# A change to a kernel

A Trainium2 kernel in raw Bass. Each change is traced through the code before it is run; then its result is given, and at the end why.

## The inputs

From the reference program:

~~~python
D_MODEL = 1024
BATCH = 1
SEQ = 2048
DEPTH = 1
DEC_BATCH = 1
DEC_SEQ = 64
PAST_LEN = 512
CHUNK = 64
GLA_HEADS = 4
GLA_DK = 64
GLA_DV = 128
GLA_GATE_RANK = 16
GLA_TAU = 16.0
GLA_W = GLA_HEADS * GLA_DV
GLA_KW = GLA_HEADS * GLA_DK
SB_HEADS = 4
SB_DH = 64
SB_W = SB_HEADS * SB_DH
SB_QBLOCK = 128
SB_KBLOCK = 128
CONV_CH = 256
CONV_W = 3
MIX_W = GLA_W + SB_W + CONV_CH
D_FF = 4 * D_MODEL
LN_EPS = 1e-5
DEEPNORM_ALPHA = (2 * DEPTH) ** 0.25
DEEPNORM_BETA = (8 * DEPTH) ** -0.25
SPLITS = (GLA_KW, GLA_KW, GLA_W, GLA_W, GLA_GATE_RANK, SB_W, SB_W, SB_W, CONV_CH, CONV_CH, CONV_CH)
N_IN = GLA_KW * 2 + GLA_W * 2 + GLA_GATE_RANK + SB_W * 3 + CONV_CH * 3
kernel_name = "hymba_gla_stickbreak_shortconv_deepnorm_step"
_drawn_inputs = setup_inputs
def setup_inputs(seed: int = 0) -> dict:
    key = jax.random.key(seed)
    ks = jax.random.split(key, 24)
    def nrm(k, shape, s=1.0):
        return jax.random.normal(k, shape, jnp.float32) * s
    return {
        "x_prompt": nrm(ks[0], (BATCH, SEQ, D_MODEL)),
        "x_sample": nrm(ks[1], (DEC_BATCH, DEC_SEQ, D_MODEL)),
        "cache_sb_k": nrm(ks[2], (DEPTH, DEC_BATCH, PAST_LEN, SB_HEADS, SB_DH)),
        "cache_sb_v": nrm(ks[3], (DEPTH, DEC_BATCH, PAST_LEN, SB_HEADS, SB_DH)),
        "state_gla": nrm(ks[4], (DEPTH, DEC_BATCH, GLA_HEADS, GLA_DK, GLA_DV), 2.0),
        "state_conv": nrm(ks[5], (DEPTH, DEC_BATCH, CONV_W - 1, CONV_CH)),
        "ln_in_g": 1.0 + nrm(ks[6], (D_MODEL,), 0.02),
        "ln_in_b": nrm(ks[7], (D_MODEL,), 0.02),
        "w_in": nrm(ks[8], (DEPTH, D_MODEL, N_IN), D_MODEL ** -0.5),
        "w_gate_up": nrm(ks[9], (DEPTH, GLA_GATE_RANK, GLA_KW), GLA_GATE_RANK ** -0.5),
        "b_gate": nrm(ks[10], (DEPTH, GLA_KW), 0.02),
        "gla_norm_g": 1.0 + nrm(ks[11], (DEPTH, GLA_W), 0.02),
        "conv_w": nrm(ks[12], (DEPTH, CONV_W, CONV_CH), CONV_W ** -0.5),
        "w_out": nrm(ks[13], (DEPTH, MIX_W, D_MODEL), MIX_W ** -0.5 * DEEPNORM_BETA),
        "ln1_g": 1.0 + nrm(ks[14], (DEPTH, D_MODEL), 0.02),
        "ln1_b": nrm(ks[15], (DEPTH, D_MODEL), 0.02),
        "w_up": nrm(ks[16], (DEPTH, D_MODEL, D_FF), D_MODEL ** -0.5),
        "w_down": nrm(ks[17], (DEPTH, D_FF, D_MODEL), D_FF ** -0.5 * DEEPNORM_BETA),
        "ln2_g": 1.0 + nrm(ks[18], (DEPTH, D_MODEL), 0.02),
        "ln2_b": nrm(ks[19], (DEPTH, D_MODEL), 0.02),
    }
def setup_inputs(seed=0):
    import zlib
    import numpy as np
    out = dict(_drawn_inputs(seed))
    spreads = {}
    factors = {'cache_sb_k': 18.695,
     'b_gate': 6.314,
     'gla_norm_g': 23.69,
     'ln1_g': 2.75,
     'ln1_b': 2.758,
     'ln2_g': 8.42,
     'ln2_b': 8.247,
     'cache_sb_v': 3.32,
     'state_conv': 3.028}
    for name, (base, spread) in spreads.items():
        noise = np.random.default_rng([zlib.crc32(name.encode()), seed]).standard_normal(out[name].shape)
        drawn = base * np.exp(spread * noise) if base else spread * noise
        out[name] = __import__('jax').numpy.asarray(drawn.astype(out[name].dtype))
    for name, factor in factors.items():
        out[name] = (out[name] * factor).astype(out[name].dtype)
    return out
~~~

## The kernel

This version passes the check below. Parts that the changes do not touch are left out, as marked.

~~~python
from contextlib import ExitStack
import numpy as np
import concourse.bass as bass
import concourse.mybir as mybir
F32 = mybir.dt.float32
F32R = mybir.dt.float32r
I32 = mybir.dt.int32
ALU = mybir.AluOpType
ACT = mybir.ActivationFunctionType
P = 128
D = 1024
KT = D // P
SEQ, DEC, PAST = 2048, 64, 512
T = SEQ + DEC
D_FF = 4 * D
HEADS, DK, DV = 4, 64, 128
CHUNK = 64
RANK = 16
TAU = 16.0
SBH, SBD = 4, 64
CONV_CH = 256
LN_EPS = 1e-5
ALPHA = 2.0 ** 0.25
MASKED = -1e30
C_GQ, C_GK, C_GV, C_GR, C_GL = 0, 256, 512, 1024, 1536
C_SQ, C_SK, C_SV, C_CB, C_CC, C_CH = 1552, 1808, 2064, 2320, 2576, 2832
Z_GQ, Z_GK, Z_GR, Z_GL, Z_SQ, Z_CB, Z_CC, Z_CH, Z_ROWS = 0, 256, 512, 1024, 1040, 1296, 1552, 1808, 2064
GROUPS = [(0, 512), (512, 512), (1024, 512), (1536, 576)]
NMAX = 576
def subtiles(start, n, width):
    return [(o, min(width, n - o)) for o in range(0, n, width)]
def moving(n):
    parts = -(-n // 512)
    return [(i * (n // parts), n // parts) for i in range(parts)]
TILES = [(t, min(P, T - t)) for t in range(0, T, P)]
class Scope:
    def __init__(self, nc, tag):
        self.nc, self.tag, self.stack, self.semaphores = nc, tag, ExitStack(), []
    def __enter__(self):
        self.stack.__enter__()
        return self
    def __exit__(self, *e):
        self.stack.__exit__(*e)
        if self.semaphores:
            self.nc.clear_and_free_semaphores(self.semaphores)
            self.nc.all_engine_barrier()
    def sb(self, name, shape, dt=F32):
        return self.stack.enter_context(self.nc.sbuf_tensor(f"{self.tag}_{name}", shape, dt))
    def ps(self, name, shape):
        return self.stack.enter_context(self.nc.psum_tensor(f"{self.tag}_{name}", shape, F32))
    def sem(self, name):
        self.semaphores.append(self.nc.alloc_semaphore(f"{self.tag}_{name}"))
        return self.semaphores[-1]
    def sems(self, name, n):
        return [self.sem(f"{name}{i}") for i in range(n)]
class OutputStores:
    def __init__(self, nc):
        self.scope = Scope(nc, "stores")
        self.results = self.scope.sems("results", 4)
        self.states = self.scope.sem("states")
        self.conv_states = self.scope.sem("conv_states")
        self.rows = self.scope.sems("rows", 5)
def load_row_broadcast(eng, dst, row, sem):
    eng.dma_start(dst, row.rearrange("(o d) -> o d", o=1).to_broadcast([P, D])).then_inc(sem, 16)
def split_product(pe, out, lhs_hi, lhs_lo, rhs_hi, rhs_lo, first, last, skip=False):
    pe.matmul(out, lhs_hi, rhs_hi, start=first, stop=False, skip_group_check=skip)
    pe.matmul(out, lhs_lo, rhs_hi, start=False, stop=False, skip_group_check=skip)
    return pe.matmul(out, lhs_hi, rhs_lo, start=False, stop=last, skip_group_check=skip)
def phase_in(nc, x_tile, ln_g, ln_b, w_in, ident_in, xn_dram, zt_dram, token_stores, lasting):
    WW = 528
# ... lines 71 to 78 left out
    NCH = len(chunks)
    WSTAGE, OUTS, BANKS = 4, 4, 6
    s = Scope(nc, "p1")
    with s:
# ... lines 83 to 123 left out
        units = []
        for g, (t0, cnt) in enumerate(GROUPS):
            for c, (pieces, kind, where) in enumerate(chunks):
                gc = g * NCH + c
                width = sum(w for _, w in pieces)
                if kind == "F":
                    for m0 in range(0, width, P):
# ... lines 131 to 137 left out
        for i, u in enumerate(units):
            by_chunk.setdefault(u["gc"], []).append((i, u))
        chunk_end = {gc: us[-1][0] + 1 for gc, us in by_chunk.items()}
        order = [("norm", 0, gtiles[0][0]), ("weights", 0)]
        for i, t in enumerate(gtiles[0]):
            order += [("norm", 0, x) for x in gtiles[0][i + 1:i + 2]] + [("turn", 0, t)]
        for g in range(len(GROUPS)):
            for c in range(NCH):
# ... lines 146 to 148 left out
                ahead = [(g + 1, t) for t in gtiles[g + 1][c:c + 1]] if g + 1 < len(GROUPS) else []
                order += [("norm", *x) for x in ahead] + [("product", gc)] + [("turn", *x) for x in ahead]
        block = s.stack.enter_context(nc.Block())
        @block.sync
# ... lines 153 to 174 left out
        def n_stores(i):
            return sum(1 if units[j]["kind"] == "F" or units[j]["what"] == "gv" else 2 for j in range(i % OUTS, i + 1, OUTS))
        slot_loads = [0] * WSTAGE
        loads_by_unit = []
# ... lines 179 to 182 left out
        def _(act):
            for what, *a in order:
                if what == "norm":
# ... lines 186 to 190 left out
                    act.activation(rstd[:c, j % 2, :], mv[:c, j % 2, 1:2], ACT.Sqrt, bias=eps[:c, :]).then_inc(std_done, 1)
                elif what == "turn":
                    g, (j, o, c) = a
                    for q in range(2):
                        act.wait_ge(turned, 2 * j + q + 1)
                        if g >= 2 and q == 0:
                            act.wait_ge(unit_done, chunk_end[(g - 1) * NCH - 1])
                        act.activation(xh[:, g % 2, 4 * q:4 * q + 4, o:o + c],
                                       ps_t[:, q, :].rearrange("p (k t) -> p k t", k=4)[:, :, :c],
                                       ACT.Copy).then_inc(xhi_done, 1)
                elif what == "weights":
                    gc = a[0]
                    width = sum(w for _, w in chunks[gc % NCH][0])
                    for k in range(KT):
                        u = gc * KT + k
                        act.wait_ge(w_inn[u % WSTAGE], 16 * loads_by_unit[u])
                        if gc >= 2 and k == 0:
                            act.wait_ge(unit_done, chunk_end[gc - 2])
                        act.activation(wh[:, gc % 2, k, :width], wst[:, u % WSTAGE, :width], ACT.Copy).then_inc(whi_done, 1)
# ... lines 210 to 224 left out
            for q in range(OUTS):
                last = max(i for i in range(len(units)) if i % OUTS == q)
                act.wait_ge(out_st[q], 16 * n_stores(last))
        @block.vector
        def _(dve):
            dve.memset(eps[:], LN_EPS).then_inc(eps_set, 1)
            for what, *a in order:
                if what == "norm":
# ... lines 233 to 250 left out
                    dve.tensor_tensor(xn[:c, sl, :], xn[:c, sl, :], g_b[:c, :], ALU.mult).then_inc(scaled, 1)
                elif what == "turn":
                    g, (j, o, c) = a
                    for q in range(2):
# ... lines 255 to 258 left out
                elif what == "weights":
                    gc = a[0]
                    width = sum(w for _, w in chunks[gc % NCH][0])
                    for k in range(KT):
                        u = gc * KT + k
# ... lines 264 to 267 left out
        def _(pool):
            pool.wait_ge(rows_in, 32)
            for what, *a in order:
                if what == "norm":
                    g, (j, o, c) = a
                    pool.wait_ge(scaled, j + 1)
                    pool.tensor_tensor(xn[:c, j % 2, :], xn[:c, j % 2, :], b_b[:c, :], ALU.add).then_inc(normed, 1)
                    pool.wait_ge(normed, j + 1)
                    t = GROUPS[g][0] + o
                    pool.dma_start(xn_dram[t:t + c, :], xn[:c, j % 2, :]).then_inc(xn_out[j % 2], 16)
            for q in range(2):
                pool.wait_ge(xn_out[q], 16 * len([j for j in range(n) if j % 2 == q]))
        @block.tensor
        def _(pe):
            pe.wait_ge(ident_loaded, 16)
            for what, *a in order:
                if what == "turn":
                    g, (j, o, c) = a
                    pe.wait_ge(normed, j + 1)
# ... lines 287 to 312 left out
def phase_gla(nc, a, zt_dram, gv_dram, mixt_dram, lasting):
    GG = [(g * 512, 512) for g in range(SEQ // 512)] + [(SEQ, DEC)]
    NG = len(GG)
    NL = len(LEVELS)
    QSCALE = DK ** -0.5
    EX, VS = 3, 3
    s = Scope(nc, "p2")
    with s:
# ... lines 321 to 353 left out
        S = s.sem
# ... lines 355 to 371 left out
        def level_blocks(g):
            nt = max(1, GG[g][1] // P)
            found = [(li, list(range(nt))) for li in range(NL)]
            return found + [(NL, list(range(x, min(nt, x + 2)))) for x in range(0, nt, 2)]
        tiles, chunks, group_tiles = [], [], []
        for g, (t0, n) in enumerate(GG):
            m = min(P, n)
            group_tiles.append([])
            for i in range(max(1, n // P)):
                cs = list(range(len(chunks), len(chunks) + m // CHUNK))
                chunks += [(len(tiles), x) for x in range(m // CHUNK)]
# ... lines 383 to 402 left out
        first = [it for it, _ in ahead(0)]
        order = [("load", 0), ("load", 1), ("gate", 0), ("gate_log", 0)] + first[:-2] + [("v_in", 0), ("turn", 0), ("kv", 0)] + first[-2:]
        for g in range(NG):
            todo = ahead(g + 1) if g + 1 < NG else []
            places = 4 * len(group_tiles[g])
            share = sum(w for _, w in todo) / places
            spent, place = 0.0, 0
            def fill():
                nonlocal spent, place
                place += 1
                while todo and (spent < share * place or place == places):
                    it, w = todo.pop(0)
                    order.append(it)
                    spent += w
            for j in group_tiles[g]:
                cs, more = tiles[j][3], j + 1 < len(tiles)
                if more:
                    order.append(("v_in", j + 1))
                if j == group_tiles[g][-2:][0] and g + 2 < NG:
                    order.append(("load", g + 2))
                order += [("intra", j), ("inter", cs[0]), ("state", cs[0])]
# ... lines 424 to 428 left out
                if more:
                    order.append(("turn", j + 1))
                fill()
                order.append(("root", j))
# ... lines 433 to 436 left out
        FIRST_STREAM = len(chunks) - 1
        def before(c):
            return 2 if c == FIRST_STREAM else c % 2
# ... lines 440 to 455 left out
        last_bank = {}
        for (g, li, t), b in bank_no.items():
            last_bank[(g, li)] = max(last_bank.get((g, li), 0), 2 * (b + 1))
        lev_by_no = {n: k for k, n in lev_no.items()}
        def halves(x, g, hs, n):
            y = x[:, :, :n].rearrange("p a (b two h) -> p a b two h", two=2, h=hs)
            return y[:, :, :, 0, :], y[:, :, :, 1, :]
        block = s.stack.enter_context(nc.Block())
        def store_tile(sp, j):
            g, i, m, cs = tiles[j]
            t = GG[g][0] + i * P
            sp.wait_ge(o_gate, j + 1)
            sp.dma_start(mixt_dram[0:512, t:t + m].rearrange("(h p) t -> p h t", p=P), on[:, j % 2, :, :m]).then_inc(on_st[j % 2], 16)
# ... lines 469 to 511 left out
        def _(act):
# ... lines 513 to 515 left out
            for step, *at in order:
# ... lines 517 to 544 left out
                elif step == "silu_exp":
# ... lines 546 to 554 left out
                    act.activation(gg[:, q, :, :n], gg[:, q, :, :n], ACT.Exp, scale=-1.0).then_inc(r_inv, 1)
                elif step == "level_arg" and at[1] < NL:
                    g, li = at
                    n, x = GG[g][1], lev_no[(g, li)]
                    act.wait_ge(lev_arg, 2 * (x - g + 1))
                    act.activation(ex[:, x % EX, :, :n], ex[:, x % EX, :, :n], ACT.Exp, scale=1.0 / TAU).then_inc(lev_exp, 1)
                elif step == "turn":
                    j = at[0]
                    m = tiles[j][2]
# ... lines 564 to 584 left out
        def _(dve):
# ... lines 586 to 590 left out
            for step, *at in order:
# ... lines 592 to 619 left out
                elif step == "silu":
# ... lines 621 to 627 left out
                    last.then_inc(gg_done, 1)
                elif step == "level_arg" and at[1] < NL:
                    g, li = at
                    n, x, q = GG[g][1], lev_no[(g, li)], g % 2
# ... lines 632 to 638 left out
                    dve.tensor_tensor(e2, b2, cut, ALU.subtract).then_inc(lev_arg, 1)
                elif step == "level_mul" and at[1] < NL:
                    g, li = at
                    n, x, q = GG[g][1], lev_no[(g, li)], g % 2
# ... lines 643 to 654 left out
                elif step == "level_put":
                    g, li = at
                    n = GG[g][1]
                    if li == 0:
                        dve.wait_ge(consts_set, 5)
                    if g >= 2 and li == 0:
                        dve.wait_ge(o_mm, tiles_before[g - 1])
                    for (lj, ts) in level_blocks(g):
# ... lines 663 to 665 left out
                        for e in range(2):
                            dve.wait_ge(lev_mm, 2 * b + e + 1)
                            if li == NL and e == 0:
                                dve.wait_ge(lev_put, 2 * b)
                            if li < NL:
# ... lines 671 to 714 left out
        def _(pe):
            pe.wait_ge(consts_in, 144)
            gates_seen = tiles_seen = 0
            for step, *at in order:
# ... lines 719 to 729 left out
                elif step == "level_product":
# ... lines 731 to 735 left out
                    for (lj, ts) in level_blocks(g):
# ... lines 737 to 739 left out
                        for e in range(2):
# ... lines 741 to 754 left out
                            mm.then_inc(lev_mm, 1)
                elif step == "turn":
                    j = at[0]
                    g, i, m, cs = tiles[j]
# ... lines 759 to 820 left out
        def _(pool):
# ... lines 822 to 824 left out
            for k, (x, t, n) in enumerate(pieces):
# ... lines 826 to 846 left out
                tmp = ctmp[:, :n]
                steps = [
                    lambda: pool.tensor_scalar(y, u[:, 2:2 + n], cw[:, x, 2:3], None, ALU.mult),
                    lambda: pool.tensor_scalar(tmp, u[:, 0:n], cw[:, x, 0:1], None, ALU.mult),
# ... lines 851 to 854 left out
                ]
                for m, step in enumerate(steps):
                    step().then_inc(c_y, 1)
                    pool.wait_ge(c_y, 6 * k + m + 1)
# ... lines 859 to 866 left out
def phase_tail(nc, a, zt_dram, mixt_dram, xn_dram, ks_dram, vs_dram, k_p, v_p, k_s, v_s, y_tile, lasting):
    BF16 = mybir.dt.bfloat16
    NF = 4
    NCH = D_FF // P // NF
    WRING, WSTG, DB = 4, 2, 3
    SIG, KEEP, AW = 2, 3, 3
    SCALE = SBD ** -0.5
    KEYS = SEQ + PAST + DEC
    NG = len(GROUPS)
    s = Scope(nc, "p3")
    with s:
# ... lines 878 to 888 left out
        stats, mv = s.sb("stats", [P, 12]), s.sb("mv", [P, 2])
        veps, rstd, power = s.sb("veps", [P, 1]), s.sb("rstd", [P, 1]), s.sb("power", [P, 1])
        identb, causalb = s.sb("identb", [P, P], BF16), s.sb("causalb", [P, P], BF16)
        qraw = s.sb("qraw", [P, 2, 256])
        qh, ql = s.sb("qh", [P, 2, 256], F32R), s.sb("ql", [P, 2, 256], F32R)
        kk = s.sb("kk", [P, 2, 512], F32R)
        vv = s.sb("vv", [P, 2, 4, P], F32R)
        tg, sg = s.sb("tg", [P, SIG, 513]), s.sb("sg", [P, SIG, 512])
        zero = s.sb("zero", [P, 1])
        keep = s.sb("keep", [P, KEEP, 513])
        aw = s.sb("aw", [P, AW, 2, 512])
        ath, atl = s.sb("ath", [P, 2, 512], F32R), s.sb("atl", [P, 2, 512], F32R)
        otmp, ob = s.sb("otmp", [64, 2, 256]), s.sb("ob", [64, 2, 256])
        ps_u, ps_d = s.ps("ps_u", [P, 2, 512]), s.ps("ps_d", [P, DB, 512])
        ps_z, ps_a, ps_o = s.ps("ps_z", [P, 512]), s.ps("ps_a", [P, 512]), s.ps("ps_o", [P, 512])
        kst = hh[:].rearrange("p a b -> p (a b)")[:, 0:2048].rearrange("p (h n) -> p h n", h=SBH)
        vst = hl[:].rearrange("p a b -> p (a b)")[:, 0:2048].rearrange("p (t h d) -> p t h d", t=4, h=SBH)
        S = s.sem
        consts_in, consts_done, ones_set = S("consts_in"), S("consts_done"), S("ones_set")
        rows_in, ln_done = S("rows_in"), S("ln_done")
        w_loaded, whi_done, wlo_done = s.sems("w_loaded", WSTG), S("whi_done"), S("wlo_done")
        xn_in, y_out = s.sems("xn_in", 9), lasting.rows
        mix_in, mix_hi, mix_lo = s.sems("mix_in", 4), S("mix_hi"), S("mix_lo")
        d_mm, d_free, x_hi = S("d_mm"), S("d_free"), S("x_hi")
        up_mm, relu_done, hh_done, sq_done, hl_done = S("up_mm"), S("relu_done"), S("hh_done"), S("sq_done"), S("hl_done")
        stats_done, var_done, veps_done, rstd_done, scaled = S("stats_done"), S("var_done"), S("veps_done"), S("rstd_done"), S("scaled")
        power_set = S("power_set")
        kraw_in, vraw_in = s.sems("kraw_in", 2), s.sems("vraw_in", 2)
        kst_hi, vst_hi, kst_lo, vst_lo, prep_out = S("kst_hi"), S("vst_hi"), S("kst_lo"), S("vst_lo"), S("prep_out")
        q_in, q_hi, q_lo = s.sems("q_in", 2), S("q_hi"), S("q_lo")
        k_in, v_in = s.sems("k_in", 2), s.sems("v_in", 2)
        z_done, sig_done, scan_done, a_dve, a_pool = S("z_done"), S("sig_done"), S("scan_done"), S("a_dve"), S("a_pool")
        a_mm, a_hi, a_free, av_done = S("a_mm"), S("a_hi"), S("a_free"), S("av_done")
        o_half, o_free, o_st = S("o_half"), S("o_free"), s.sems("o_st", 2)
        gtiles, n = [], 0
        for (t0, cnt) in GROUPS:
            gtiles.append([(n + i, o, c) for i, (o, c) in enumerate(subtiles(t0, cnt, P))])
            n += len(gtiles[-1])
        heads, units, slots, items = [], [], [], []
        def add_head(h, t0, n, blocks):
            j = len(heads)
            heads.append(dict(h=h, t0=t0, n=n))
            for x, (chunk, width, tiles, widths, kbs) in enumerate(blocks):
                slot0, item0 = len(slots), len(items)
                for i in range(len(tiles)):
                    slots.append((len(units), i, None if x == 0 else units[-1]["slot0"] + i))
                for y in range(0, len(kbs), 2):
                    items.append((len(units), y, kbs[y:y + 2]))
                units.append(dict(head=j, chunk=chunk, width=width, tiles=tiles, widths=widths, diag=x == 0,
                                  slot0=slot0, slot1=len(slots), item0=item0, item1=len(items)))
            heads[j].update(slot1=len(slots), item1=len(items))
        group_heads = []
        for g in range(SEQ // 512):
            for b in range(2):
                for h in range(SBH):
                    diag = (g, 512, [(0, P), (P, P)], [P * (2 * b + 1), P * (2 * b + 2)], [(P * x, P, max(0, x - 2 * b)) for x in range(2 * b + 2)])
                    full = [(c, 512, [(0, P), (P, P)], [512, 512], [(P * x, P, 0) for x in range(4)]) for c in range(g - 1, -1, -1)]
                    add_head(h, 512 * g + 256 * b, 256, [diag] + full)
            group_heads.append(len(heads))
        for h in range(SBH):
            add_head(h, SEQ, DEC, [(5, DEC, [(0, DEC)], [DEC], [(0, DEC, 0)]),
                                   (4, PAST, [(0, DEC)], [PAST], [(P * x, P, 0) for x in range(4)])])
        group_heads[-1] = len(heads)
        due, at = [], 0.0
        for u, _, _ in items:
            at = max(units[u]["slot1"] + 1, at + 0.5)
            due.append(int(at))
        attention, head_end, periods = [], {}, []
        for n in range(due[-1] + 2):
            periods.append(len(attention))
            live = n < len(slots)
            u = slots[n][0] if live else None
            turns, weighs = [k for k in range(len(items)) if due[k] == n], [k for k in range(len(items)) if due[k] == n - 1]
            if live and n == units[u]["slot0"]:
                if u + 1 < len(units):
                    attention.append(("k_load", u + 1))
                j = units[u]["head"]
                if j + 1 < len(heads) and (u == 0 or units[u - 1]["head"] != j):
                    attention.append(("q_load", j + 1))
            if live:
                attention.append(("z", n))
            attention += [("turn", k) for k in turns[:1]] + [("weigh", k) for k in weighs]
            if live:
                attention.append(("scan", n))
            attention += [("lo", k) for k in turns[:1]]
            if live:
                attention.append(("mul", n))
                j = units[u]["head"]
                if n + 1 == heads[j]["slot1"] and j + 1 < len(heads):
                    attention.append(("q_prep", j + 1))
            for k in turns[1:]:
                attention += [("turn", k), ("lo", k)]
            for k in weighs:
                j = units[items[k][0]]["head"]
                if k + 1 == heads[j]["item1"]:
                    attention.append(("o_out", j))
                    head_end[j] = len(attention)
            for v in range(len(units)):
                if n == max(units[v]["slot1"] - 1, due[units[v - 2]["item1"] - 1] + 1 if v >= 2 else 0):
                    attention.append(("v_load", v))
        group_end = [head_end[x - 1] for x in group_heads]
        dense, wunits = [], []
        def weights(*what):
            wunits.append(what)
            return len(wunits) - 1
        def out_steps(g):
            steps = [("mix", g, k) for k in range(KT)]
            for kh in range(2):
                for h in range(2):
                    u = weights("out", kh, h, 0)
                    weights("out", kh, h, 1)
                    for ti in range(len(gtiles[g])):
                        steps.append(("out", g, kh, h, ti, u))
                        if kh == h == 1 and ti >= 1:
                            steps.append(("ln1", g, ti - 1))
            return steps
        def up(g, c, f):
            return ("up", g, c, f, weights("up", c, f))
        def down(g, c, h):
            u = weights("down", c, h, 0)
            weights("down", c, h, 1)
            return [("down", g, c, h, ti, u) for ti in range(len(gtiles[g]))]
        def ups(steps):
            return [i for i, st in enumerate(steps) if st[0] == "up"]
        dense += [("rows", 0)] + [("xn", 0, ti) for ti in range(len(gtiles[0]))] + [("mix_load", 0, k) for k in range(4)] + out_steps(0)
        dense += [("ln1", 0, len(gtiles[0]) - 1), ("pause", 12)] + [("xturn", 0, ti) for ti in range(len(gtiles[0]))]
        late = 0
        for g in range(NG):
            ffn, more = [up(g, 0, f) for f in range(NF)], len(gtiles[g + 1]) if g + 1 < NG else 0
            for c in range(NCH - 1):
                ffn += [up(g, c + 1, f) for f in range(2)]
                ffn += down(g, c, 0) + down(g, c, 1)
                if c == NCH - 2 and more:
                    ffn += [("mix_load", g + 1, k) for k in range(4)]
                ffn += [up(g, c + 1, f) for f in range(2, NF)]
            if more:
                ffn += out_steps(g + 1)
                d0, d1 = down(g, NCH - 1, 0), down(g, NCH - 1, 1)
                ffn += d0[:1] + [("ln1", g + 1, more - 1)] + d0[1:] + [("rows", 1 + g)]
                for ti in range(max(len(d1), more)):
                    ffn += d1[ti:ti + 1] + ([("xturn", g + 1, ti - 1)] if ti else [])
                ffn.append(("xturn", g + 1, more - 1))
                for ti in range(more):
                    ffn.insert(ups(ffn)[12 + ti] + 1, ("xn", g + 1, ti))
            else:
                ffn += down(g, NCH - 1, 0)
                for ti, st in enumerate(down(g, NCH - 1, 1)):
                    ffn += [st, ("ln2", g, ti), ("y", g, ti)]
            for ti in range(late):
                ffn.insert(ups(ffn)[ti + 1] + 1, ("ln2", g - 1, ti))
                ffn.insert(ups(ffn)[ti + 2] + 1, ("y", g - 1, ti))
            if late and more:
                ffn.insert(ups(ffn)[8], ("rows", NG + g))
            late = len(gtiles[g])
            dense += ffn
        cost = {"up": 5.4, "down": 2.7, "out": 2.7, "pause": 2.7}
        mixed = [i for i, st in enumerate(dense) if st[0] == "mix" and st[2] == 0]
        quiet = set()
        for g in range(1, NG):
            last = [i for i, st in enumerate(dense) if st[:2] == ("xturn", g)][-1]
            quiet |= set(range([i for i, st in enumerate(dense) if st[:4] == ("out", g, 1, 1)][0], last + 1))
        price = [0.0 if i in quiet or i >= mixed[-1] else cost.get(st[0], 0.0) * (st[1] if st[0] == "pause" else 1) for i, st in enumerate(dense)]
        unit_end = {}
        for i, st in enumerate(dense):
            if st[0] in ("out", "down"):
                unit_end[st[5]] = unit_end[st[5] + 1] = i
            elif st[0] == "up":
                unit_end[st[4]] = i
        order, next_w, put = [("w_load", 0), ("w_load", 1)], 0, 0
        def add_attention(upto):
            nonlocal put
            order.extend(attention[put:upto])
            put = max(put, upto)
        def split_weights(i):
            nonlocal next_w
            while next_w < len(wunits) and (next_w < WRING or unit_end[next_w - WRING] < i):
                order.append(("w", next_w))
                if next_w + WSTG < len(wunits):
                    order.append(("w_load", next_w + WSTG))
                next_w += 1
        order += [("p_load", 0), ("q_load", 0), ("p_load", 1), ("pk", 0, 0), ("pk", 0, 1), ("pv", 0), ("p_store", 0), ("q_prep", 0), ("k_load", 0)]
        steps = []
        for c in range(1, 6):
            steps += [[("pk", c, 0)], [("pk", c, 1)], [("pv", c)], [("p_store", c)] + ([("p_load", c + 1)] if c < 5 else [])]
        for n, x in enumerate(steps):
            add_attention(max(i for i in periods if i <= group_end[0] * (n + 1) // (len(steps) + 1)))
            order += x
            if n == 3:
                split_weights(-1)
        add_attention(group_end[0])
        begun, spent = put, 0.0
        for i, st in enumerate(dense):
            if i in mixed:
                add_attention(group_end[st[1]])
            if st[0] in ("up", "down", "out"):
                order.append(st)
                split_weights(i)
            elif st[0] == "mix":
                order.append(st)
                if st[2] + 4 < KT:
                    order.append(("mix_load", st[1], st[2] + 4))
            elif st[0] != "pause":
                order.append(st)
            spent += price[i]
            if i < mixed[-1]:
                add_attention(begun + int((len(attention) - begun) * spent / sum(price)))
        assert put == len(attention) and next_w == len(wunits)
        n_d = n_up = n_a = n_ln = n_rows = n_turn = 0
        d_no, up_no, a_no, ln_no, rows_no, x_no, down_end, up_end, unit_count, chunk_count = {}, {}, {}, {}, {}, {}, {}, {}, {}, {}
        for st in order:
            if st[0] in ("out", "down"):
                d_no[st] = n_d
                n_d += 1
                unit_count[st[5]] = unit_count[st[5] + 1] = ("d", n_d)
                if st[0] == "down":
                    down_end[st[1:3]] = n_d
                chunk_count[st[1]] = n_d
            elif st[0] == "up":
                up_no[st] = n_up
                n_up += len(moving(GROUPS[st[1]][1]))
                unit_count[st[4]] = ("up", n_up)
                up_end[st[1:3]] = up_end[st[1]] = n_up
            elif st[0] == "xturn":
                d_no[st], x_no[st] = n_d, n_turn
                n_d, n_turn = n_d + 2, n_turn + 2
                d_no[("turned", st[1])] = n_d
            elif st[0] in ("turn", "pk"):
                a_no[st] = n_a
                n_a += 1
            elif st[0] == "rows":
                n_rows += 1
                rows_no[st] = (n_rows, n_ln)
            elif st[0] in ("ln1", "ln2"):
                ln_no[st] = (n_ln, n_rows)
                n_ln += 1
        n_mul = [0]
        for n in range(len(slots)):
            n_mul.append(n_mul[-1] + n % 2)
        def res_at(g, ti):
            return ti + 4 * (g % 2)
        def hidden_at(c, f):
            return (NF + f if c % 2 else f) if f < 2 else f
        def hidden_free(g, c, f):
            gc = g * NCH + c - (2 if f < 2 else 1)
            return down_end[divmod(gc, NCH)] if gc >= 0 else 0
        def mix_stage(g, k):
            x = (0 if g else NF) + k % 2
            return (hh if k % 4 < 2 else hl)[:, x, :GROUPS[g][1]]
        def wait_weights(eng, n):
            eng.wait_ge(a_dve, n + 1 - n_mul[n + 1])
            if n_mul[n + 1]:
                eng.wait_ge(a_pool, n_mul[n + 1])
        def wait_mul(eng, n):
            if n % 2:
                eng.wait_ge(a_pool, n_mul[n + 1])
            else:
                eng.wait_ge(a_dve, n + 1 - n_mul[n + 1])
        def turned_columns(k):
            u, y, kbs = items[k]
            nq, found, off = heads[units[u]["head"]]["n"], [], 0
            for k0, kn, i0 in kbs:
                found.append((k0, kn, i0, off, nq - P * i0))
                off += nq - P * i0
            return found, off, kbs[0][1]
        ck = a["cache_sb_k"][0, 0].rearrange("t h d -> t (h d)")
        cv = a["cache_sb_v"][0, 0].rearrange("t h d -> t (h d)")
        sources = [(k_p[512 * c:512 * c + 512, :], v_p[512 * c:512 * c + 512, :], 4, P) for c in range(4)]
        sources += [(ck, cv, 4, P), (k_s, v_s, 1, DEC)]
        def raw_k(c):
            return res[:, 4 + 2 * (c % 2), :].rearrange("p (t d) -> p t d", t=4)
        def raw_v(c):
            return res[:, 5 + 2 * (c % 2), :].rearrange("p (t d) -> p t d", t=4)
        N_PREP = len(sources)
        PREP_STORES = 16 * (1 + SBH)
# ... lines 1163 to 1165 left out
        def _(sp):
# ... lines 1167 to 1169 left out
            for what, *at in order:
                if what == "w_load":
                    u = at[0]
                    if u >= WSTG:
                        sp.wait_ge(wlo_done, u - WSTG + 1)
                    kind, *w = wunits[u]
                    dst = wst[:, u % WSTG, :]
                    if kind == "up":
# ... lines 1178 to 1192 left out
                elif what == "xn":
                    g, ti = at
                    j, o, c = gtiles[g][ti]
                    if g >= 2 and ti < 4:
                        sp.wait_ge(y_out[ti], 16 * (g - 1))
                    elif g == 1 and ti == 0:
                        sp.wait_ge(kst_lo, 4 * N_PREP)
                        sp.wait_ge(vst_lo, N_PREP)
# ... lines 1201 to 1232 left out
                elif what == "q_load":
                    j = at[0]
                    hd = heads[j]
                    if j >= 2:
                        sp.wait_ge(q_lo, j - 1)
# ... lines 1238 to 1240 left out
                elif what == "k_load":
# ... lines 1242 to 1244 left out
                    if u >= 2:
                        sp.wait_ge(z_done, units[u - 2]["slot1"])
                    sp.dma_start(kk[:, u % 2, :un["width"]].bitcast(F32),
                                 ks_dram[heads[un["head"]]["h"], :, 512 * un["chunk"]:512 * un["chunk"] + un["width"]]).then_inc(k_in[u % 2], 16)
                elif what == "v_load":
                    u = at[0]
                    un = units[u]
                    nt, m = sources[un["chunk"]][2:]
                    if u >= 2:
                        sp.wait_ge(av_done, units[u - 2]["item1"])
                    sp.dma_start(vv[:m, u % 2, :nt, :].bitcast(F32),
                                 vs_dram[heads[un["head"]]["h"], :m, 4 * un["chunk"]:4 * un["chunk"] + nt, :]).then_inc(v_in[u % 2], 16)
                elif what == "o_out":
                    j = at[0]
                    hd = heads[j]
                    sp.wait_ge(o_free, j + 1)
                    sp.dma_start(mixt_dram[512 + SBD * hd["h"]:512 + SBD * (hd["h"] + 1), hd["t0"]:hd["t0"] + hd["n"]],
# ... lines 1262 to 1265 left out
        def _(act):
# ... lines 1267 to 1270 left out
            for what, *at in order:
# ... lines 1272 to 1278 left out
                elif what == "mix":
                    g, k = at
                    n_stage[k % 4] += 16
                    act.wait_ge(mix_in[k % 4], n_stage[k % 4])
                    if g and k == 0:
                        act.wait_ge(up_mm, up_end[g - 1])
                    act.activation(xh[:, k, :GROUPS[g][1]], mix_stage(g, k).bitcast(F32), ACT.Copy).then_inc(mix_hi, 1)
# ... lines 1286 to 1293 left out
                elif what == "up":
                    g, c, f, u = at
                    for x, (o, cc) in enumerate(moving(GROUPS[g][1])):
# ... lines 1297 to 1301 left out
                        if hidden_free(g, c, f):
                            act.wait_ge(d_mm, hidden_free(g, c, f))
                        elif c == 0 and f == 0:
                            act.wait_ge(prep_out, PREP_STORES * N_PREP)
                            act.wait_ge(mix_lo, KT)
                        act.wait_ge(relu_done, i + 1)
                        act.activation(hh[:, hidden_at(c, f), o:o + cc], r[:, i % 2, :cc], ACT.Square).then_inc(hh_done, 1)
                elif what == "pk":
                    c, p = at
                    nt, m = sources[c][2:]
                    act.wait_ge(a_mm, a_no[("pk", c, p)] + 1)
                    if c and p == 0:
                        act.wait_ge(prep_out, PREP_STORES * c)
                    for e in range(2):
# ... lines 1316 to 1321 left out
                elif what == "q_prep":
                    j = at[0]
                    n = heads[j]["n"]
                    act.wait_ge(q_in[j % 2], 32 * (j // 2 + 1))
                    if j >= 2:
                        act.wait_ge(z_done, heads[j - 2]["slot1"])
                    act.activation(qh[:, j % 2, :n], qraw[:, j % 2, :n], ACT.Copy).then_inc(q_hi, 1)
                elif what == "z":
                    n = at[0]
                    u, i, _ = slots[n]
                    m, w = units[u]["tiles"][i][1], units[u]["widths"][i]
# ... lines 1333 to 1338 left out
                    act.activation(sg[:m, n % SIG, :w], ps_z[:m, :w], ACT.Sigmoid, scale=SCALE).then_inc(sig_done, 1)
                elif what == "turn":
                    k = at[0]
                    _, w, kn = turned_columns(k)
                    act.wait_ge(a_mm, a_no[("turn", k)] + 1)
                    if k >= 2:
                        act.wait_ge(av_done, k - 1)
                    act.activation(ath[:kn, k % 2, :w], ps_a[:kn, :w], ACT.Copy).then_inc(a_hi, 1)
                elif what == "o_out":
                    j = at[0]
                    n = heads[j]["n"]
                    act.wait_ge(av_done, heads[j]["item1"])
                    if j >= 2:
                        act.wait_ge(o_free, j - 1)
                    act.activation(otmp[:, j % 2, :n], ps_o[64:128, :n], ACT.Copy).then_inc(o_half, 1)
        @block.vector
        def _(dve):
# ... lines 1356 to 1359 left out
            def add_product(d, g, h, ti, scale):
                c = gtiles[g][ti][2]
                dve.wait_ge(d_mm, d + 1)
                if (g, h, ti) in sums:
                    dve.wait_ge(d_free, sums[(g, h, ti)])
                sums[(g, h, ti)] = d + 1
                acc = res[:c, res_at(g, ti), 512 * h:512 * h + 512]
                dve.scalar_tensor_tensor(out=acc, in0=acc, scalar=scale, in1=ps_d[:c, d % DB, :], op0=ALU.mult, op1=ALU.add).then_inc(d_free, 1)
            def layer_norm(step, g, ti):
                n, rows = ln_no[(step, g, ti)]
                c = gtiles[g][ti][2]
                acc = res[:c, res_at(g, ti), :]
                dve.wait_ge(d_free, max(sums[(g, 0, ti)], sums[(g, 1, ti)]))
                dve.bn_stats(stats[:c, 0:6], acc[:, 0:512]).then_inc(stats_done, 1)
                dve.bn_stats(stats[:c, 6:12], acc[:, 512:1024]).then_inc(stats_done, 1)
# ... lines 1375 to 1385 left out
            for what, *at in order:
# ... lines 1387 to 1439 left out
                elif what == "q_prep":
                    j = at[0]
                    n = heads[j]["n"]
                    dve.wait_ge(q_hi, j + 1)
                    dve.tensor_tensor(ql[:, j % 2, :n], qraw[:, j % 2, :n], qh[:, j % 2, :n].bitcast(F32), ALU.subtract).then_inc(q_lo, 1)
                elif what == "scan":
                    n = at[0]
                    u, i, before = slots[n]
                    m, w = units[u]["tiles"][i][1], units[u]["widths"][i]
# ... lines 1449 to 1458 left out
                    dve.tensor_tensor_scan(keep[:m, n % KEEP, 512 - w:513][:, ::-1], tg[:m, n % SIG, 512 - w:513][:, ::-1],
                                           zero[:m, :].to_broadcast([m, w + 1]), start, ALU.mult, ALU.add).then_inc(scan_done, 1)
                elif what == "mul" and at[0] % 2 == 0:
                    n = at[0]
                    u, i, _ = slots[n]
                    m, w = units[u]["tiles"][i][1], units[u]["widths"][i]
                    dve.wait_ge(scan_done, n + 1)
                    dve.wait_ge(sig_done, 2 * n + 2)
                    if u >= AW:
                        dve.wait_ge(a_mm, a_no[("turn", units[u - AW]["item1"] - 1)] + 1)
                    dve.tensor_tensor(aw[:m, u % AW, i, :w], sg[:m, n % SIG, :w], keep[:m, n % KEEP, 513 - w:513], ALU.mult).then_inc(a_dve, 1)
                elif what == "lo":
# ... lines 1471 to 1473 left out
                    dve.tensor_tensor(atl[:kn, k % 2, :w], ps_a[:kn, :w], ath[:kn, k % 2, :w].bitcast(F32), ALU.subtract).then_inc(a_free, 1)
                elif what == "o_out":
                    j = at[0]
                    n = heads[j]["n"]
                    dve.wait_ge(o_half, j + 1)
                    if j >= 2:
# ... lines 1480 to 1482 left out
        def _(pool):
            pool.memset(power[:], -0.5).then_inc(power_set, 1)
            pool.wait_ge(power_set, 1)
            for what, *at in order:
                if what in ("ln1", "ln2"):
# ... lines 1488 to 1492 left out
                    pool.tensor_tensor(rstd[:c, :], veps[:c, :], power[:c, :], ALU.pow).then_inc(rstd_done, 1)
                if what == "mul" and at[0] % 2:
                    n = at[0]
                    u, i, _ = slots[n]
                    m, w = units[u]["tiles"][i][1], units[u]["widths"][i]
                    pool.wait_ge(scan_done, n + 1)
                    pool.wait_ge(sig_done, 2 * n + 2)
                    if u >= AW:
                        pool.wait_ge(a_mm, a_no[("turn", units[u - AW]["item1"] - 1)] + 1)
                    pool.tensor_tensor(aw[:m, u % AW, i, :w], sg[:m, n % SIG, :w], keep[:m, n % KEEP, 513 - w:513], ALU.mult).then_inc(a_pool, 1)
        @block.tensor
        def _(pe):
            pe.wait_ge(consts_in, 32)
            pe.wait_ge(consts_done, 2)
            for what, *at in order:
# ... lines 1508 to 1569 left out
                elif what == "z":
                    n = at[0]
                    u, i, _ = slots[n]
                    un = units[u]
                    (o, m), w, sl = un["tiles"][i], un["widths"][i], un["head"] % 2
                    pe.wait_ge(q_lo, un["head"] + 1)
                    pe.wait_ge(k_in[u % 2], 16 * (u // 2 + 1))
                    if n:
# ... lines 1578 to 1581 left out
                    pe.matmul(ps_z[:m, :w], ql[:, sl, o:o + m], kk[:, u % 2, :w], start=False, stop=True, skip_group_check=True).then_inc(z_done, 1)
                elif what == "turn":
                    k = at[0]
                    u, y, _ = items[k]
                    x = a_no[("turn", k)]
                    wait_weights(pe, units[u]["slot1"] - 1)
                    if x:
                        pe.wait_ge(a_free, x)
                    for k0, kn, i0, off, nq in turned_columns(k)[0]:
                        for i in range(i0, len(units[u]["tiles"])):
                            o, m = units[u]["tiles"][i]
                            c0 = off + o - P * i0
                            mm = pe.transpose(ps_a[:kn, c0:c0 + m], aw[:m, u % AW, i, k0:k0 + kn], ident[:m, :m])
                    mm.then_inc(a_mm, 1)
                elif what == "weigh":
                    k = at[0]
                    u, y, _ = items[k]
                    j = units[u]["head"]
                    pe.wait_ge(a_free, a_no[("turn", k)] + 1)
                    pe.wait_ge(v_in[u % 2], 16 * (u // 2 + 1))
                    opens = units[u]["diag"] and y == 0
                    if opens and j:
                        pe.wait_ge(o_free, j)
                    for x, (k0, kn, i0, off, nq) in enumerate(turned_columns(k)[0]):
                        out, vs = ps_o[:, P * i0:P * i0 + nq], vv[:kn, u % 2, y + x, :]
                        pe.matmul(out, vs, ath[:kn, k % 2, off:off + nq], start=opens and x == 0, stop=False, skip_group_check=True)
                        mm = pe.matmul(out, vs, atl[:kn, k % 2, off:off + nq], start=False, stop=k + 1 == heads[j]["item1"], skip_group_check=True)
                    mm.then_inc(av_done, 1)
def build_program(nc, a):
    def dram(name, shape):
        return nc.dram_tensor(name, shape, F32, kind="Internal").ap()
# ... lines 1613 to 1623 left out
    def x_tile(j):
        t, c = TILES[j]
        return x_p[t:t + c, :] if t < SEQ else x_s[t - SEQ:t - SEQ + c, :]
    def y_tile(j):
        t, c = TILES[j]
        return a["y_prompt"][0][t:t + c, :] if t < SEQ else a["y_sample"][0][t - SEQ:t - SEQ + c, :]
    def token_stores(what, t, n):
        if what == "gv":
            return [(gv_dram[t:t + n, :], 0, 512)]
        if t < SEQ:
            return [(k_p[t:t + n, :], 0, 256), (v_p[t:t + n, :], 256, 512)]
        return [(k_s[t - SEQ:t - SEQ + n, :], 0, 256), (v_s[t - SEQ:t - SEQ + n, :], 256, 512)]
# ... lines 1636 to 1640 left out
OUTPUTS = {
# ... lines 1642 to 1670 left out
LEVELS = (32, 16, 8, 4, 2, 1)
def kernel(**inputs):
# ... lines 1673 to 1676 left out
    for name, value in {**inputs, **shape_constants()}.items():
        value = np.ascontiguousarray(value)
        arrays[f"in_{name}"] = value
        aps[name] = nc.dram_tensor(f"in_{name}", value.shape, mybir.dt.from_np(value.dtype), kind="ExternalInput").ap()
    for name, shape in OUTPUTS.items():
        aps[name] = nc.dram_tensor(f"out_{name}", shape, F32, kind="ExternalOutput").ap()
# ... lines 1683 to 1686 left out
~~~

## The check

Each version is built for the chip and then run in the instruction-level simulator with its race detector on. The run must end, and the outputs must be finite and agree with the reference within bounds. A version can fail by a data race, a semaphore race, a deadlock, NaN or inf, wrong values, a read of memory that it has not written, or a refusal by the build. The simulator fills memory that was never written with NaN and refuses most reads of bytes that still belong to an earlier tile.

## Change 1, to the kernel above

~~~diff
--- before.py
+++ after.py
@@ -951,11 +951,10 @@
         group_heads[-1] = len(heads)
         due, at = [], 0.0
         for u, _, _ in items:
-            at = max(units[u]["slot1"] + 1, at + 0.5)
+            at = max(units[u]["slot1"] + 1, at + (1.0 if units[u]["tiles"][0][1] == P else 0.5))
             due.append(int(at))
-        attention, head_end, periods = [], {}, []
+        attention, head_end, periods = [], {}, [0]
         for n in range(due[-1] + 2):
-            periods.append(len(attention))
             live = n < len(slots)
             u = slots[n][0] if live else None
             turns, weighs = [k for k in range(len(items)) if due[k] == n], [k for k in range(len(items)) if due[k] == n - 1]
@@ -982,10 +981,11 @@
                 j = units[items[k][0]]["head"]
                 if k + 1 == heads[j]["item1"]:
                     attention.append(("o_out", j))
-                    head_end[j] = len(attention)
+                    head_end[j] = n + 1
             for v in range(len(units)):
                 if n == max(units[v]["slot1"] - 1, due[units[v - 2]["item1"] - 1] + 1 if v >= 2 else 0):
                     attention.append(("v_load", v))
+            periods.append(len(attention))
         group_end = [head_end[x - 1] for x in group_heads]
         dense, wunits = [], []
         def weights(*what):
@@ -1057,8 +1057,9 @@
         order, next_w, put = [("w_load", 0), ("w_load", 1)], 0, 0
         def add_attention(upto):
             nonlocal put
-            order.extend(attention[put:upto])
-            put = max(put, upto)
+            if upto > put:
+                order.extend(attention[periods[put]:periods[upto]])
+                put = upto
         def split_weights(i):
             nonlocal next_w
             while next_w < len(wunits) and (next_w < WRING or unit_end[next_w - WRING] < i):
@@ -1071,7 +1072,7 @@
         for c in range(1, 6):
             steps += [[("pk", c, 0)], [("pk", c, 1)], [("pv", c)], [("p_store", c)] + ([("p_load", c + 1)] if c < 5 else [])]
         for n, x in enumerate(steps):
-            add_attention(max(i for i in periods if i <= group_end[0] * (n + 1) // (len(steps) + 1)))
+            add_attention(group_end[0] * (n + 1) // (len(steps) + 1))
             order += x
             if n == 3:
                 split_weights(-1)
@@ -1091,8 +1092,8 @@
                 order.append(st)
             spent += price[i]
             if i < mixed[-1]:
-                add_attention(begun + int((len(attention) - begun) * spent / sum(price)))
-        assert put == len(attention) and next_w == len(wunits)
+                add_attention(begun + int((len(periods) - 1 - begun) * spent / sum(price)))
+        assert put == len(periods) - 1 and next_w == len(wunits)
         n_d = n_up = n_a = n_ln = n_rows = n_turn = 0
         d_no, up_no, a_no, ln_no, rows_no, x_no, down_end, up_end, unit_count, chunk_count = {}, {}, {}, {}, {}, {}, {}, {}, {}, {}
         for st in order:
~~~

### Trace

1. The diff, hunk by hunk.
 - Hunk 1: `at` advances by 1.0 for items whose unit has 128-row tiles and by 0.5 otherwise. `periods` starts at `[0]` and loses its append at the top of the loop. This moves `turn`, `lo`, `weigh`, `o_out` and `v_load` through `due`.
 - Hunk 2: `head_end[j] = n + 1` is now a period number, and `periods.append(len(attention))` moves to the end of the period.
 - Hunk 3: `add_attention` takes a period number and emits whole periods.
 - Hunk 4: the prep interleave passes a plain period number.
 - Hunk 5: the dense interleave and the assert count periods.
 - No buffer, bank or semaphore is declared or resized. What moves is the order of work, among others over `ps_a`, `ath`, `atl`, `aw`, `vv`, `ps_o` and their semaphores.

2. Period indexing. After the loop `periods` has `due[-1] + 3` entries, so `len(periods) - 1 == due[-1] + 2`. The last head's final weigh sits in period `due[-1] + 1`, so its `head_end` is `due[-1] + 2`. `add_attention(group_end[st[1]])` at `mixed[-1]` therefore reaches `put == len(periods) - 1`. The slice `attention[periods[put]:periods[upto]]` is contiguous from call to call. The assert and the indices hold.

3. Counts. Full-row heads number 4 groups x 2 x 4 = 32 (0 to 31). Their units number 8(1+2+3+4) = 80, with two slots each, so slots 0 to 159. Items: 48 full units x 2 = 96, 16 diagonals with b=0 x 1 = 16, 16 diagonals with b=1 x 2 = 32, total 144 (0 to 143). The decode heads 32 to 35 follow, with one slot per unit.

4. First trips of `due`. Unit 0 (slot1 = 2, one item): due 3. Unit 1 (slot1 = 4): due 5. A b=1 diagonal with slot1 = x gives x+1 and x+2, and the next unit starts at x+3. A full unit does the same. No backlog forms, and each full-row period holds at most one turn.

5. Does group 0 ask for keys before they are prepared? The last group-0 item is due at 18, so `group_end[0]` is 20. The first chunk-1 `k_load` is in period 14, emitted when `20*(n+1)//21 >= 15`, that is at n = 15. By then all four chunk-1 steps, `p_store` included, are in the order. This closes.

6. Is the `aw` ring of 3 still fed in time? For a steady unit with slot0 = s, the unit three back has slot1 = s-4 and last due s-2, before the muls at s. At the border, the mul of slot 162 needs the last turn of unit 79, item 143, due 162. It is `turns[:1]` of that period, placed ahead of `mul`. The order is sound there.

7. Is `v_load` before its weigh? In steady state it falls at slot1-1, and the weigh at slot1+2 or later. For the first cached decode unit (unit 81), v-2 is unit 79 with due 162, so the load ends period 163. Its items are due at 163 and weighed in 164. That holds.

8. Border dues, by hand. Unit 79 has slot1 = 160: item 142 gets at = 161.0 and item 143 gets at = 162.0. Unit 80 (decode diagonal, slot 160, slot1 = 161) has `tiles[0][1]` = 64, so item 144 gets at = max(162, 162.5) = 162.5 and due 162. Unit 81 (slot1 = 162): item 145 gets max(163, 163.0) = 163, and item 146 gets 163.5, due 163. So period 162 turns 143 and 144, and period 163 turns 145 and 146 and weighs 143 and 144. Before the change, items 142 and 143 were both due at 161 (161.0 and 161.5), which kept 143 out of item 144's period.

9. Does that pair of weighs matter? Item 143 is the last of head 31, and item 144 opens head 32. Period 163 is emitted by the construction as: `("z", 163)`, `("turn", 145)`, `("weigh", 143)`, `("weigh", 144)`, `scan`, `("lo", 145)`, `mul`, `("turn", 146)`, `("lo", 146)`, then `("o_out", 31)`. The `o_out` append follows the `for k in turns[1:]` loop.

10. Tensor engine in period 163. Weigh 144 has `diag` and `y == 0`, so `if opens and j: pe.wait_ge(o_free, j)` waits for `o_free >= 32`. The store side's `sp.wait_ge(o_free, j + 1)` shows one increment per head, so 32 requires head 31's `o_out`. The vector engine's increment itself is in the left-out lines, but its `dve.wait_ge(o_half, j + 1)` is printed and needs `o_half >= 32`.

11. Who raises `o_half` to 32? The scalar engine does, with `act.activation(otmp[...], ps_o[64:128, :n], ACT.Copy).then_inc(o_half, 1)` at `("o_out", 31)`. In its own stream that follows `("turn", 146)`, where it first does `act.wait_ge(a_mm, a_no[("turn", k)] + 1)`. That count is reached only by the tensor engine's transposes for turn 146, which come after weigh 144 in its stream.

12. The cycle is: tensor at weigh 144 waits for `o_free` 32; vector `o_out` 31 waits for `o_half` 32; scalar `o_out` 31 stands behind turn 146's `a_mm` wait; turn 146's transposes stand behind weigh 144. Can the tensor queue step around it? The Trainium skill's TensorE page says only LDWEIGHTS is pulled ahead and MATMULs stay in program order; a transpose is a matmul. The scalar queue is described as strict FIFO, and a wait on a stream holds what follows. Nothing breaks the loop.

13. Could the dense interleave cut this apart? Whole periods are now emitted together, and inserting other steps between periods never moves `o_out` 31 ahead of turn 146. The cycle is independent of timing.

14. Is there an earlier meeting of the same kind? In full-row periods there is one turn per period, hence one weigh, so a last and an opening weigh never share one. Among later decode heads: item 147 is due at 164 alone, after 145 and 146 at 163, so the border does not repeat.

15. Ring waits for `ath` (`av_done`), `ps_a` (`a_free`) and `aw` (`a_mm`) are unchanged, the first numbered by item and the other two from the final order, so no race shows before the border. The build has no slot check over raw semaphores in the printed lines.

16. Weighing: the one fault found is certain on every schedule, at the passage from head 31 to head 32. The forecast is that the program builds, runs through the prompt attention, then stops with tensor, scalar and vector engines waiting on each other.

Verdict before the run: it deadlocks (chance of passing: 4 in 100).

### Result

The version deadlocked.

~~~text
DeadlockException: Deadlock detected!
simulate(): machine quiescent with 10 timeline(s) still parked — deadlock:
  Core 0: DVE waits for ACT, ACT waits for PE, PE waits for DVE.
  Core 0: DVE is stuck at I-16777 (TensorTensor, kernel.py:1475): p3_a_hi (Sem172) is 146 and must be >= 147. ACT I-12579 (Activation, kernel.py:1347) would add 1, but comes 1 instruction after I-12578, where ACT is stuck; 9 more instructions would add to it.
  Core 0: ACT is stuck at I-12578 (EventSemaphore, just before kernel.py:1347): p3_a_mm (Sem171) is 158 and must be >= 159. PE I-27299 (Matmult, kernel.py:1595) would add 1, but comes 4 instructions after I-27293, where PE is stuck; 9 more instructions would add to it.
  Core 0: PE is stuck at I-27293 (Matmult, kernel.py:1608): p3_o_free (Sem176) is 31 and must be >= 32. DVE I-16780 (TensorTensor, kernel.py:1482) would add 1, but comes 2 instructions after I-16777, where DVE is stuck; 4 more instructions would add to it.
  Core 0: PL is stuck at I-18240 (EventSemaphore, just before kernel.py:1503): p3_scan_done (Sem168) is 164 and must be >= 166. DVE I-16790 (TensorScalarPtr, kernel.py:1460) would add 1, but comes 7 instructions after I-16777, where DVE is stuck; 3 more instructions would add to it.
  Core 0: SP is stuck at I-9418 (DMACopy, kernel.py:1262): p3_o_free (Sem176) is 31 and must be >= 32. DV
~~~

## Trying a fix

Steps 8 to 12 found it. PE, at weigh 144, has p3_o_free 31 and needs 32; DVE's lo 146 needs p3_a_hi 147; ACT's turn 146 needs p3_a_mm 159. The SP entry is cut. A head's opening item must be due after the previous head's last.

~~~diff
--- before.py
+++ after.py
@@ -951,6 +951,7 @@
         group_heads[-1] = len(heads)
         due, at = [], 0.0
-        for u, _, _ in items:
-            at = max(units[u]["slot1"] + 1, at + (1.0 if units[u]["tiles"][0][1] == P else 0.5))
+        for u, y, _ in items:
+            at = max(units[u]["slot1"] + 1, at + (1.0 if units[u]["tiles"][0][1] == P else 0.5),
+                     int(at) + (1 if units[u]["diag"] and y == 0 else 0))
             due.append(int(at))
         attention, head_end, periods = [], {}, [0]
~~~

Item 144 becomes due at 163, 145 at 163, 146 at 164 and 147 at 165, so no opening weigh shares a period with the previous head's last. Later decode heads repeat this every two periods. The decode lag grows: the mul of slot 167 needs turn 150, due 167 and placed before it, and every v_load still precedes its weigh. Full-row dues do not move. The remaining risk lies in the left-out waits and the unreached tail. Chance of passing: 86 in 100.

The patched version passed the check.

The pass confirms that PE no longer parks at weigh 144 and that the rest completes; the patched version was not run on a chip. The patch cures the fault. It gives up the period that items 143 and 144 shared, and the last due moves from 169 to 170. Full-row dues stay. "A head's opening item must be due after the previous head's last" is too strong: `o_out` placed before the opening weigh would also do.

## Why change 1 failed

A weigh that opens a head waits for the previous head's `o_out`, so nothing that stands ahead of that `o_out` on the scalar or vector stream may wait, directly or through another engine, for tensor work behind the opening weigh. Here `turn` 146 and `lo` 146 did. The printed `wait_ge(o_free, j)` sets this. With 0.5 throughout, item 143 was due at 161 and weighed in period 162. The Trainium skill's TensorE page lets only LDWEIGHTS move ahead, so a chip should hang too (not run).

The trace in hindsight. The forecast was right, by the real cause. Steps 8 to 11 decided it.

Step 12 is false in "vector `o_out` 31 waits for `o_half` 32": the vector engine never got there. It stood at `lo` 146, and `o_out` 31 lies behind it.

The list in step 9 is incomplete: period 163 also holds `("k_load", 84)` before `z`, `("q_prep", 34)` after `mul`, and the loads `("v_load", 81)` and `("v_load", 82)` at its end. None bears on the cycle.

The other numbers recount correctly: 80 units, 160 slots, 144 items, period 20 for `group_end[0]`, n = 15.

Step 10 left the `o_free` increment to unprinted lines; the message confirms it as a DVE TensorTensor. The wait of `lo` was also unprinted. The failing run already gets past the key-preparation order of step 5. The patched version, with the same full-row dues, passes with the race detector on, which supports step 15 for its order.

To carry over. When a schedule change moves items between periods, list for each border between kinds of work which items now share a period. Where the step that reopens an accumulator waits for the step that frees it, check each stream that the freeing passes through. No step ahead of the freeing there may wait, directly or through another engine, on work that stands behind the reopening.
